# A change to a kernel

A Trainium2 kernel in raw Bass. Each change is traced through the code before it is run; then its result is given, and at the end why.

## The inputs

From the reference program:

~~~python
D_MODEL = 1024
BATCH = 1
SEQ = 512
DEPTH = 1
DEC_BATCH = 8
DEC_SEQ = 1
PAST_LEN = 4096
PAGE_SIZE = 128
CHUNK = 128
A_HEADS = 8
A_HEAD_DIM = D_MODEL // A_HEADS
A_WIDTH = A_HEADS * A_HEAD_DIM
B_HEAD_DIM = 64
B_HEADS = D_MODEL // B_HEAD_DIM
B_WIDTH = B_HEADS * B_HEAD_DIM
W_LORA = 64
A_LORA = 64
G_LORA = 128
SHIFT_WIDTH = 3 * B_WIDTH + W_LORA + A_LORA + G_LORA
OFF_U = 0
OFF_V = A_WIDTH
OFF_SHIFT = 2 * A_WIDTH
OFF_GATE_A = OFF_SHIFT + SHIFT_WIDTH
OFF_GATE_B = OFF_GATE_A + D_MODEL
IN_COLS = OFF_GATE_B + D_MODEL
N_GROUPS = 4
EXPERTS_PER_GROUP = 8
N_EXPERTS = N_GROUPS * EXPERTS_PER_GROUP
TOP_K = 2
D_EXPERT = 256
RMS_EPS = 1e-6
LN_EPS = 1e-5
GN_EPS = 64e-5
kernel_name = 'hybrid_sgu_rwkv7_hmoe_step'
~~~

The reference program's inputs, by name, type and shape:

~~~text
x_prompt: float32 [1, 512, 1024]
x_sample: float32 [8, 1, 1024]
state_wkv: float32 [1, 8, 16, 64, 64]
state_shift: float32 [1, 8, 3328]
norm_mix_w: float32 [1, 1024]
w_in: float32 [1, 1024, 7424]
sgu_ln_w: float32 [1, 8, 128]
sgu_ln_b: float32 [1, 8, 128]
sgu_w_s: float32 [1, 8, 128, 128]
sgu_b: float32 [1, 8, 128]
rwkv_mu: float32 [1, 3328]
w_lora_up: float32 [1, 64, 1024]
w_bias: float32 [1, 1024]
a_lora_up: float32 [1, 64, 1024]
a_bias: float32 [1, 1024]
g_lora_up: float32 [1, 128, 1024]
k_k: float32 [1, 1024]
k_a: float32 [1, 1024]
r_k: float32 [1, 16, 64]
lnx_w: float32 [1, 16, 64]
lnx_b: float32 [1, 16, 64]
proj_a: float32 [1, 1024, 1024]
proj_b: float32 [1, 1024, 1024]
w_out: float32 [1, 1024, 1024]
norm_ffn_w: float32 [1, 1024]
router_group: float32 [1, 1024, 4]
router_group_bias: float32 [1, 4]
router_expert: float32 [1, 1024, 32]
router_expert_bias: float32 [1, 32]
moe_w_gate: float32 [1, 32, 1024, 256]
moe_w_up: float32 [1, 32, 1024, 256]
moe_w_down: float32 [1, 32, 256, 1024]
norm_final_w: float32 [1024]
~~~

## The kernel

This version passes the check below. Parts that the changes do not touch are left out, as marked.

~~~python
import math
from contextlib import ExitStack
import concourse.bass as bass
from concourse import mybir
F32 = mybir.dt.float32
I32 = mybir.dt.int32
ALU = mybir.AluOpType
ACT = mybir.ActivationFunctionType
AX = mybir.AxisListType
P = 128
D = 1024
NK = D // P
TP = 512
TS = 8
T = TP + TS
TH = T // 2
NT = TP // P
# ... lines 18 to 23 left out
LEVELS = (2, 4, 8, 16, 32)
# ... lines 25 to 30 left out
NE = 32
NG = 4
EG = NE // NG
DE = 256
CAP = P // 2
SLOTS = 7
SPARE = 26 % SLOTS
EXTRA = 2 * T // CAP
BLOCKS = NE + EXTRA
LISTS = BLOCKS + 4
# ... lines 41 to 45 left out
class Steps:
    def __init__(self, eng, sem, base=0):
        self.eng, self.sem, self.n, self.base = eng, sem, 0, base
    def did(self, ins):
        ins.then_inc(self.sem, 1)
        self.n += 1
    def wait(self):
        self.eng.wait_ge(self.sem, self.base + self.n)
# ... lines 54 to 65 left out
        step.did(eng.scalar_tensor_tensor(out=t, in0=t, scalar=-0.5, in1=x, op0=ALU.mult, op1=ALU.mult))
        step.wait()
        step.did(eng.scalar_tensor_tensor(out=y, in0=t, scalar=1.5, in1=y, op0=ALU.add, op1=ALU.mult))
# ... lines 69 to 74 left out
    start, rows = VEC[name]
    return m.vecs[:, start:start + rows]
def open_phase(nc):
    ctx, sems = ExitStack(), []
    def sem(name):
        sems.append(nc.alloc_semaphore(name))
        return sems[-1]
# ... lines 82 to 85 left out
    return ctx, (lambda n, s, d=F32: ctx.enter_context(nc.sbuf_tensor(n, s, d))), \
# ... lines 87 to 90 left out
        step.did(eng.affine_select(out=view, in_=view, compare_op=op, fill=fill, base=base,
                                   pattern=pattern, channel_multiplier=cm))
# ... lines 93 to 107 left out
        rows = m.causal[HD * half:HD * (half + 1), :]
# ... lines 109 to 127 left out
def phase_tokens(nc, m, a):
    ctx, sb, ps, sem = open_phase(nc)
    with ctx:
        x = sb("x_tok", [P, NT + 1, D])
        sq = sb("x_sq", [P, D])
        rows = sb("vec_rows", [P, P])
        shift_rows = sb("shift_rows", [TS, SHIFT])
        ms = sb("x_ms", [P, NT + 1])
        rstd = sb("x_rstd", [P, NT + 1])
        half = sb("x_half", [P, NT + 1])
        wide = sb("wide_levels", [P, 1 + len(LEVELS), P])
# ... lines 139 to 141 left out
        pss = ps("ps_s", [P, 512])
        s_x = [sem(f"t_x{j}") for j in range(NT + 1)]
        s_vec, s_shift, s_sq, s_ms, s_rstd, s_scaled, s_xt, s_xe, s_zero = \
# ... lines 145 to 170 left out
        def _(eng):
# ... lines 172 to 184 left out
            for j in range(NT + 1):
                n = P if j < NT else TS
                for h in range(2):
                    eng.wait_ge(s_xt, 2 * j + h + 1)
                    w = vec(m, "norm_mix_w")[:, 4 * h:4 * h + 4].unsqueeze(2).to_broadcast([P, 4, n])
                    src = psx[:, 2 * (j % 2) + h, 0:4 * n].rearrange("p (k t) -> p k t", t=n)
# ... lines 191 to 215 left out
    step.did(eng.scalar_tensor_tensor(out=out, in0=diff[:, :], scalar=mu, in1=cols[:, 1:T + 1],
                                      op0=ALU.mult, op1=ALU.add))
# ... lines 218 to 226 left out
def phase_lora_inputs(nc, m, a):
    ctx, sb, ps, sem = open_phase(nc)
    with ctx:
# ... lines 230 to 238 left out
        s_w = [sem("l_w0"), sem("l_w1")]
        s_p, s_e, s_step, s_xs, s_t = (sem("l_" + n) for n in ("p", "e", "step", "xs", "t"))
# ... lines 241 to 294 left out
def phase_rkv(nc, m, a):
    ctx, sb, ps, sem = open_phase(nc)
    with ctx:
# ... lines 298 to 311 left out
        pss = ps("rk_pss", [P, 2, 512])
        s_w = [sem("r_w0"), sem("r_w1")]
# ... lines 314 to 457 left out
def phase_chunks(nc, m, a):
    ctx, sb, ps, sem = open_phase(nc)
    with ctx:
# ... lines 461 to 475 left out
        bank = [[ps(f"ck_b{g}{n}", [P, 512]) for n in range(4)] for g in range(G)]
        s_step, s_init, s_px, s_pi, s_ar, s_bk, s_v2, s_fin, s_sto, s_out, s_l_free = \
# ... lines 478 to 480 left out
        s_eo, s_tb, s_nt, s_w, s_xz, s_rhs, s_u, s_y, s_s = \
# ... lines 482 to 517 left out
        def _(eng):
# ... lines 519 to 528 left out
            for c in range(NC):
# ... lines 530 to 583 left out
                for g in range(G):
# ... lines 585 to 592 left out
                    for n in range(GP):
                        p = g * GP + n
                        eng.matmul(b64(b[2])[lo, n, :], wv[:, p, 0, :], L[:, p, 0, CH:P], start=(n == 0), stop=False,
                                   skip_group_check=True)
                        last = eng.matmul(b64(b[3])[hi, n, :], wv[:, p, 1, :], L[:, p, 1, CH:P], start=(n == 0), stop=False,
                                          skip_group_check=True)
# ... lines 599 to 604 left out
                for g in range(G):
# ... lines 606 to 612 left out
                    for n in range(GP):
                        p = g * GP + n
                        eng.matmul(b64(b[2])[lo, n, :], wv[lo, p, 0, :], mb[lo, p, CH:P], start=False, stop=True,
                                   skip_group_check=True)
                        last = eng.matmul(b64(b[3])[hi, n, :], wv[hi, p, 1, :], mb[hi, p, CH:P], start=False, stop=True,
                                          skip_group_check=True)
# ... lines 619 to 626 left out
        def _(eng):
# ... lines 628 to 647 left out
            with eng.Fori(0, NC) as c:
# ... lines 649 to 669 left out
                for g in range(G):
                    eng.wait_ge(s_u[g], c + 1)
                    eng.activation(wv[lo, grp(g), 0, :], b64(bank[g][1])[lo], ACT.Copy).then_inc(s_u_e[g], 1)
                for g in range(G):
                    eng.wait_ge(s_y[g], c + 1)
                    y = m.r[:, grp(g), bass.ds(c * CH, CH)]
                    eng.activation(y[lo], b64(bank[g][2])[lo], ACT.Copy).then_inc(s_y_e[g], 1)
                    eng.activation(y[hi], b64(bank[g][3])[hi], ACT.Copy).then_inc(s_y_e[g], 1)
                    eng.wait_ge(s_st[g], c + 2)
                    eng.activation(wv[lo, grp(g), 0, :], st[lo, grp(g), :], ACT.Copy).then_inc(s_s0[g], 1)
            for g in range(G):
                eng.wait_ge(s_fin, g + 1)
                eng.activation(sto[:, grp(g), :], b4(bank[g][2])[0:HD], ACT.Copy).then_inc(s_sto, 1)
        @block.vector
        def _(eng):
# ... lines 685 to 687 left out
            step.wait()
# ... lines 689 to 703 left out
            with eng.Fori(0, NC) as c:
# ... lines 705 to 721 left out
                for lv in range(NL):
                    for g in range(G):
                        eng.wait_ge(s_w[g], c * NL + lv + 1)
# ... lines 725 to 733 left out
                for g in range(G):
# ... lines 735 to 737 left out
                    body.wait()
# ... lines 739 to 774 left out
def phase_gating(nc, m, a):
    ctx, sb, ps, sem = open_phase(nc)
    with ctx:
# ... lines 778 to 787 left out
        rstd = sb("uv_rstd", [P, NT + 1])
# ... lines 789 to 794 left out
        pst = ps("uv_pst", [P, 512])
        psx = ps("uv_psx", [P, 512])
        psw = ps("uv_psw", [P, 512])
        pss = ps("uv_pss", [P, 512])
        (s_row, s_pv, s_pu, s_gv, s_gu, s_t, s_ve, s_rs, s_vn, s_sp, s_ya, s_step, s_zero, s_vns, s_cv) = \
            (sem("u_" + n) for n in ("row", "pv", "pu", "gv", "gu", "t", "ve", "rs", "vn", "sp", "ya", "step", "zero",
                                     "vns", "cv"))
        block = ctx.enter_context(nc.Block())
        row = lambda ap: ap.rearrange("l h d -> l (h d)").partition_broadcast(P).rearrange("p l d -> p (l d)")
        @block.sync
        def _(eng):
            for t, src in ((lnw, a["sgu_ln_w"]), (lnb, a["sgu_ln_b"]), (sbias, a["sgu_b"])):
                eng.dma_start(t[:, :], row(src)).then_inc(s_row, 16)
# ... lines 808 to 819 left out
        def _(eng):
# ... lines 821 to 824 left out
            def turn_v(h):
# ... lines 826 to 829 left out
                eng.transpose(psx[0:TS, 0:P], gv[:, TP:T], m.ident[:, :]).then_inc(s_t, 1)
# ... lines 831 to 861 left out
        def _(eng):
            eng.memset(mv[:, :, :], 1.0).then_inc(s_zero, 1)
            eng.wait_ge(s_zero, 1)
# ... lines 865 to 867 left out
            with eng.Fori(0, NP // 2) as i:
                body = Steps(eng, s_step, i * GATING_STEPS)
                for x in range(2):
                    h = i * 2 + x
                    hs = bass.ds(h * P, P)
                    eng.wait_ge(s_t, h + 1)
                    for c in range(NT + 1):
                        n = P if c < NT else TS
                        src = pst[:, c * P:(c + 1) * P] if c < NT else psx[0:TS, 0:P]
                        body.did(eng.bn_stats(st[0:n, c, :], src))
                    body.wait()
# ... lines 879 to 882 left out
                    body.wait()
# ... lines 884 to 886 left out
                    for c in range(NT + 1):
                        n = P if c < NT else TS
                        src = pst[:, c * P:(c + 1) * P] if c < NT else psx[0:TS, 0:P]
# ... lines 890 to 895 left out
                    body.wait()
# ... lines 897 to 899 left out
                    body.wait()
# ... lines 901 to 903 left out
                    body.wait()
# ... lines 905 to 911 left out
                    body.wait()
# ... lines 913 to 921 left out
def phase_merge(nc, m, a):
    ctx, sb, ps, sem = open_phase(nc)
    with ctx:
# ... lines 925 to 927 left out
        sq = sb("mg_sq", [P, 2, TP])
# ... lines 929 to 943 left out
        (s_gl, s_pg, s_g, s_pp, s_mg, s_m, s_yc, s_sq, s_v, s_var, s_l, s_og, s_ln, s_rs, s_yb, s_step) = \
            (sem("m_" + n) for n in ("gl", "pg", "g", "pp", "mg", "m", "yc", "sq", "v", "var", "l", "og", "ln", "rs",
                                     "yb", "step"))
        (s_ys, s_yst, s_ysr, s_ms, s_ycs, s_sqs, s_vs, s_vars, s_lns, s_rss, s_ybs, s_pool, s_sdone, s_cv) = \
            (sem("m_" + n) for n in ("ys", "yst", "ysr", "ms", "ycs", "sqs", "vs", "vars", "lns", "rss", "ybs",
# ... lines 949 to 961 left out
        def _(eng):
            eng.dma_start(gl[:, :], a["g_lora_up"][0]).then_inc(s_gl, 16)
            for n in range(4, 2 * NP):
                if n == 15:
# ... lines 966 to 969 left out
                    eng.dma_start(m.w_lo[:, :].rearrange("p (k c) -> p k c", c=D),
                                  a["w_out"][0, 0:NK // 2 * P].rearrange("(k p) c -> p k c", p=P)).then_inc(m.s_w_out, 16)
# ... lines 972 to 975 left out
        def _(eng):
# ... lines 977 to 982 left out
            for n in range(2 * NP):
# ... lines 984 to 987 left out
                for p in pairs(n):
                    if p >= 2:
                        eng.wait_ge(s_var, p - 1)
                    eng.matmul(psn[p % 2][:, :], m.headones[:, :], m.r[:, p, 0:TP], start=True, stop=True).then_inc(s_m, 1)
# ... lines 992 to 1010 left out
                for p in pairs(n):
                    eng.wait_ge(s_sq, p + 1)
                    eng.matmul(psn[p % 2][:, :], m.headones[:, :], sq[:, p % 2, :], start=True, stop=True).then_inc(s_v, 1)
                if pairs(n):
                    lora(2 * n + 1)
                if n == 5:
                    eng.wait_ge(s_ysr, 1)
                    eng.matmul(by_pair(psn[1]), m.headones[:, :], y_sample, start=True, stop=True).then_inc(s_ms, 1)
        @block.scalar
        def _(eng):
            for n in range(2 * NP):
# ... lines 1022 to 1025 left out
                for p in pairs(n):
# ... lines 1027 to 1029 left out
                    eng.activation(sq[:, p % 2, :], m.r[:, p, 0:TP], ACT.Square).then_inc(s_sq, 1)
                for p in pairs(n):
                    eng.wait_ge(s_l, p + 1)
                    eng.activation(split(og[:, p, :]), halves(psl), ACT.Copy).then_inc(s_og, 1)
# ... lines 1034 to 1040 left out
                if n == 5:
                    eng.wait_ge(s_ycs, 1)
                    eng.activation(sqs[:, :, :], y_sample, ACT.Square).then_inc(s_sqs, 1)
# ... lines 1044 to 1049 left out
        def _(eng):
            step = Steps(eng, s_step)
            def do(ins):
                step.did(ins)
                step.wait()
# ... lines 1055 to 1073 left out
            def normed(p):
                y = m.r[:, p, 0:TP]
                do(eng.scalar_tensor_tensor(out=y, in0=y, scalar=math.sqrt(HD), in1=var[:, p // 2 % 2, p % 2],
                                            op0=ALU.mult, op1=ALU.mult))
                do(eng.scalar_tensor_tensor(out=y, in0=y, scalar=vec(m, "lnx_w")[:, p:p + 1], in1=m.bonus[:, p, 0:TP],
                                            op0=ALU.mult, op1=ALU.add))
                eng.scalar_tensor_tensor(out=y, in0=y, scalar=vec(m, "lnx_b")[:, p:p + 1], in1=og[:, p, 0:TP],
                                         op0=ALU.add, op1=ALU.mult).then_inc(s_yb, 1)
            for n in range(2 * NP):
# ... lines 1083 to 1097 left out
                if n == 7:
                    eng.wait_ge(s_rss, 1)
                    row = [P, NP, TS]
                    do(eng.scalar_tensor_tensor(out=y_sample, in0=y_sample, scalar=math.sqrt(HD), in1=vars_[:, :, :],
                                                op0=ALU.mult, op1=ALU.mult))
                    do(eng.tensor_tensor(y_sample, y_sample, vec(m, "lnx_w").unsqueeze(2).to_broadcast(row), ALU.mult))
                    do(eng.tensor_tensor(y_sample, y_sample, m.bonus[:, :, TP:T], ALU.add))
                    do(eng.tensor_tensor(y_sample, y_sample, vec(m, "lnx_b").unsqueeze(2).to_broadcast(row), ALU.add))
                    eng.tensor_tensor(y_sample, y_sample, og[:, :, TP:T], ALU.mult).then_inc(s_ybs, 1)
                eng.wait_ge(s_pp, n + 1)
                eng.wait_ge(s_g, n + 1)
                if n < NP:
                    eng.tensor_tensor(split(m.mg[:, n, :]), halves(psp), split(g[:, :]), ALU.mult).then_inc(s_mg, 1)
                else:
                    eng.tensor_tensor(split(t[:, :]), halves(psp), split(g[:, :]), ALU.mult).then_inc(s_mg, 1)
                    eng.wait_ge(s_mg, n + 1)
                    do(eng.tensor_tensor(m.mg[:, n - NP, :], t[:, :], m.mg[:, n - NP, :], ALU.add))
# ... lines 1115 to 1119 left out
                if n == 5:
                    eng.wait_ge(s_ms, 1)
# ... lines 1122 to 1127 left out
        def _(eng):
            eng.wait_ge(s_ybs, 1)
            step = Steps(eng, s_pool)
            def do(ins):
                step.did(ins)
                step.wait()
            step.did(eng.tensor_tensor(m.S[:, :, :], m.S[:, :, :], over_i(wd), ALU.mult))
            do(eng.tensor_tensor(T1, over_j(sa[:, :]), over_i(b), ALU.mult))
            do(eng.tensor_tensor(m.S[:, :, :], m.S[:, :, :], T1, ALU.add))
            do(eng.tensor_tensor(T1, over_j(v), over_i(k), ALU.mult))
# ... lines 1138 to 1145 stand in the diff
def phase_residual(nc, m, a):
    ctx, sb, ps, sem = open_phase(nc)
    with ctx:
        x2 = sb("rs_x2", [P, NT + 1, D])
        w_hi = sb("rs_w", [P, NK // 2, D])
        rt = sb("rs_rt", [P, NK, NG + NE])
        rb = sb("rs_rb", [P, NG + NE])
        gf = sb("rs_gf", [P, D])
        xn = sb("rs_xn", [P, 2, D])
        xnT = sb("rs_xnT", [P, NK, T])
        ms = sb("rs_ms", [P, NT + 1])
        rstd = sb("rs_rstd", [P, NT + 1])
# ... lines 1158 to 1171 stand in the diff
            eng.dma_start(w_hi[:, :, :], a["w_out"][0, NK // 2 * P:D].rearrange("(k p) c -> p k c", p=P)).then_inc(s_w, 16)
            for j in range(NT):
# ... lines 1174 to 1279 stand in the diff
    ctx, sb, ps, sem = open_phase(nc)
    NTT = NT + 1
    with ctx:
        mx = sb("ro_mx", [P, NTT])
        pr = sb("ro_pr", [P, NE])
        g_oh = sb("ro_goh", [P, NTT, NG])
        gx = sb("ro_gx", [P, NTT, NG])
        q4 = sb("ro_q4", [P, NTT, NG])
# ... lines 1288 to 1299 left out
        nth = sb("ro_nth", [P, EXTRA])
# ... lines 1301 to 1307 left out
        xg = sb("ex_xg", [P, 2, D])
        xgT = sb("ex_xgT", [P, 2, NK, P])
        sg = sb("ex_sg", [P, 2, P])
        hT = sb("ex_hT", [P, 2, DE // P, CAP])
# ... lines 1312 to 1318 left out
        psr = ps("ro_ps", [P, 512])
        pst = ps("ex_pst", [P, 2, 512])
        psg = [ps(f"ex_psg{n}", [P, 512]) for n in range(2)]
        psh = ps("ex_psh", [P, 512])
        psd = [ps(f"ex_psd{n}", [P, 512]) for n in range(2)]
        (s_step, s_io, s_d, s_x, s_m, s_pc, s_val, s_pos, s_sc, s_e, s_passes) = \
            (sem("g_" + n) for n in ("step", "io", "d", "x", "m", "pc", "val", "pos", "sc", "e", "passes"))
        s_in = [sem(f"e_x{n}") for n in range(2)]
        s_y = [sem(f"e_y{n}") for n in range(2)]
        (s_idx, s_t, s_te, s_gu, s_sg, s_h, s_ht, s_hte, s_down, s_yo, s_xz, s_list, s_now, s_gate, s_gu_free, s_d_free) = \
            (sem("e_" + n) for n in ("idx", "t", "te", "gu", "sg", "h", "ht", "hte", "d", "yo", "xz", "list", "now", "gate",
# ... lines 1330 to 1337 left out
        def _(eng):
# ... lines 1339 to 1342 left out
            for rows in halves_of:
                eng.dma_start(idx_all[rows, :, :], m.d_table.rearrange("(s n) c -> s n c", s=CAP)).then_inc(s_idx, 16)
# ... lines 1345 to 1356 left out
            for j, r in enumerate(rows_of):
                eng.dma_start(m.x2[0:r, j, :], m.d_x2[j * P:j * P + r, :]).then_inc(m.s_x2, 16)
            eng.dma_start(m.gain[:, :], a["norm_final_w"].partition_broadcast(P)).then_inc(m.s_x2, 16)
        @code.gpsimd
        def _(eng):
            eng.iota(pr[:, :], [[-1, NE]], base=NE, channel_multiplier=0, allow_small_or_imprecise_dtypes=True).then_inc(s_io, 1)
            eng.iota(nth[:, :], [[1, EXTRA]], base=0, channel_multiplier=0, allow_small_or_imprecise_dtypes=True).then_inc(s_io, 1)
# ... lines 1364 to 1369 left out
            eng.wait_ge(s_xz, 2)
# ... lines 1371 to 1387 left out
            for j in range(NE // 2):
                eng.wait_ge(s_t, j + 1)
# ... lines 1390 to 1395 left out
            with eng.Fori(0, n) as q:
                eng.wait_ge(s_now, q * 2 + 1)
                eng.sem_inc(s_gate, 1)
                eng.indirect_dma_start(out=xg[0:CAP, 0, :], out_offset=None, in_=m.d_tok,
                                       in_offset=bass.IndirectOffsetOnAxis(ap=gidx_now[0:CAP, 0:1], axis=0),
# ... lines 1401 to 1409 left out
        def _(eng):
            eng.wait_ge(s_m, 1)
            def ranks(first, last):
                return psr[:, first * NE:last * NE].rearrange("p (t e) -> p t e", e=NE)
            eng.matmul(ranks(0, NT), m.below[:, :], member[:, 0:NT, :], start=True, stop=False, skip_group_check=True)
            eng.matmul(ranks(NT, NTT), m.below[0:TS, :], member[0:TS, NT:NTT, :], start=False, stop=False, skip_group_check=True)
            eng.matmul(ranks(NTT, NTT + 1), m.ones[0:TS, :], member[0:TS, NT:NTT, :], start=False, stop=False,
                       skip_group_check=True)
            for j in range(NT):
                last = eng.matmul(ranks(j + 1, NTT + 1), m.ones[:, :],
                                  member[:, j, :].unsqueeze(1).to_broadcast([P, NTT - j, NE]),
                                  start=False, stop=(j == NT - 1), skip_group_check=True)
            last.then_inc(s_pc, 1)
            def turn(at):
                for kk in range(NK):
                    last = eng.transpose(pst[:, kk // 4, (kk % 4) * P:(kk % 4 + 1) * P], xg[:, at, kk * P:(kk + 1) * P],
# ... lines 1426 to 1432 stand in the diff
                                          xgT[:, at, kk, slots], w[:, kk, :, h, :], start=(kk == 0), stop=(kk == NK - 1))
                last.then_inc(s_gu, 1)
            def turn_h(out):
                eng.transpose(psh[:, 0:P], sg[:, out, :], m.ident[:, :]).then_inc(s_ht, 1)
            def down(x, out):
                for kk in range(DE // P):
                    for h, rows in enumerate(halves_of):
                        last = eng.matmul(psd[out][rows, :], hT[:, out, kk, :], m.wd[x][:, kk, h * 512:(h + 1) * 512],
                                          start=(kk == 0), stop=(kk == DE // P - 1))
                last.then_inc(s_down, 1)
            def turn_pair(j):
                eng.wait_ge(s_in[j % 2], 16 * (j // 2 + 1))
                if j:
                    eng.wait_ge(s_te, 2 * j)
                turn(j % 2)
# ... lines 1448 to 1454 left out
            for k in range(NE):
                eng.wait_ge(s_te, 2 * (k // 2) + 2)
                eng.wait_ge(m.s_gate_up[k % SLOTS], 32 * (k // SLOTS + 1))
# ... lines 1458 to 1470 left out
            with eng.Fori(0, n) as q:
                eng.wait_ge(s_te, q * 2 + (NE + 2))
                eng.wait_ge(m.s_gate_up[SPARE], q * 32 + 160)
# ... lines 1474 to 1483 left out
                turn(0)
        @code.scalar
        def _(eng):
# ... lines 1487 to 1490 left out
            def rows(at):
                eng.activation(xgT[:, at, 0:4, :], pst[:, 0, :].rearrange("p (k s) -> p k s", s=P), ACT.Copy).then_inc(s_te, 1)
            def silu(out):
                eng.activation(sg[:, out, :], psg[out][:, 0:P], ACT.Silu).then_inc(s_sg, 1)
            def hidden(out):
                eng.activation(hT[:, out, :, :], psh[:, 0:P].rearrange("p (k s) -> p k s", s=CAP), ACT.Copy).then_inc(s_hte, 1)
            eng.wait_ge(s_t, 1)
            rows(0)
            for k in range(NE):
# ... lines 1500 to 1503 left out
                if k % 2 == 0:
                    eng.wait_ge(s_t, k // 2 + 2)
# ... lines 1506 to 1509 left out
            with eng.Fori(0, n) as q:
# ... lines 1511 to 1515 left out
                eng.wait_ge(s_t, q + (NE // 2 + 2))
                rows(0)
        @code.vector
        def _(eng):
            step = Steps(eng, s_step)
            def do(ins):
                step.did(ins)
                step.wait()
            def first_max(src, width, best, out, scratch):
                full = [P, NTT, width]
                do(eng.tensor_reduce(best, src, AX.X, ALU.max))
                do(eng.tensor_tensor(scratch, src, best.unsqueeze(2).to_broadcast(full), ALU.is_ge))
# ... lines 1528 to 1533 stand in the diff
            do(eng.tensor_scalar(q4[:, :, :], g_oh[:, :, :], -1.0, 3e38, ALU.add, ALU.mult))
            do(eng.tensor_tensor(masked.rearrange("p t (g e) -> p t g e", g=NG),
                                 m.logits[:, :, NG:NG + NE].rearrange("p t (g e) -> p t g e", g=NG),
                                 q4[:, :, :].unsqueeze(3).to_broadcast([P, NTT, NG, EG]), ALU.add))
            first_max(masked, NE, top[:, 0, :], oh[:, 0], q32)
            do(eng.scalar_tensor_tensor(out=masked, in0=oh[:, 0], scalar=-3e38, in1=masked, op0=ALU.mult, op1=ALU.add))
            first_max(masked, NE, top[:, 1, :], oh[:, 1], q32)
            do(eng.tensor_tensor(member[:, :, :], oh[:, 0], oh[:, 1], ALU.add))
# ... lines 1542 to 1548 stand in the diff
            do(eng.tensor_copy(block, rank))
            step.did(eng.tensor_scalar(need[:, :], need[:, :], CAP.bit_length() - 1, None, ALU.logical_shift_right))
            do(eng.tensor_scalar(block, block, CAP.bit_length() - 1, None, ALU.logical_shift_right))
            do(eng.tensor_scalar(extra[:, :], need[:, :], -1.0, 0.0, ALU.add, ALU.max))
# ... lines 1553 to 1558 left out
            do(eng.scalar_tensor_tensor(out=slot, in0=rank, scalar=float(LISTS), in1=over, op0=ALU.mult, op1=ALU.add))
            do(eng.scalar_tensor_tensor(out=slot, in0=block, scalar=float(1 - CAP * LISTS), in1=slot, op0=ALU.mult, op1=ALU.add))
            do(eng.tensor_tensor(slot, slot, base[:, :].unsqueeze(1).to_broadcast([P, NTT, NE]), ALU.add))
            do(eng.tensor_tensor(placed, oh[:, :, :, :], slot.unsqueeze(1).to_broadcast([P, 2, NTT, NE]), ALU.mult))
# ... lines 1563 to 1569 stand in the diff
            do(eng.tensor_scalar(m.block_expert[:, :], owner[:, :], float(NE - 1), None, ALU.min))
            do(eng.tensor_scalar(m.passes[:, 0:1], end[:, NE - 1:NE], 1.0, None, ALU.max))
            eng.sem_inc(s_passes, 1)
            eng.wait_ge(s_x, 2)
# ... lines 1574 to 1578 left out
            for half, rows in enumerate(halves_of):
                eng.tensor_copy(gidx[rows, :], idx_all[rows, half:NE + 2:2, 0]).then_inc(s_list, 1)
            for half, rows in enumerate(halves_of):
                eng.tensor_copy(sidx[rows, :], idx_all[rows, :, 1 + half]).then_inc(s_list, 1)
            def rows(at):
                eng.tensor_copy(xgT[:, at, 4:8, :], pst[:, 1, :].rearrange("p (k s) -> p k s", s=P)).then_inc(s_te, 1)
# ... lines 1585 to 1595 left out
            eng.wait_ge(s_t, 1)
            rows(0)
            for k in range(NE):
                eng.wait_ge(s_sg, k + 1)
                product(k % 2)
                if k % 2 == 0:
                    eng.wait_ge(s_t, k // 2 + 2)
# ... lines 1603 to 1607 left out
            with eng.Fori(0, n) as q:
                eng.tensor_copy(gidx_now[0:CAP, :], idx_all[0:CAP, bass.ds(q + (NE + 1), 1), 0]).then_inc(s_now, 1)
# ... lines 1610 to 1613 left out
                eng.tensor_copy(sidx_now[:, :], sidx[:, bass.ds(q + NE, 1)]).then_inc(s_now, 1)
                result(0)
                eng.sem_inc(s_d_free, 1)
                eng.wait_ge(s_t, q + (NE // 2 + 2))
                rows(0)
def phase_final(nc, m, a):
    ctx, sb, ps, sem = open_phase(nc)
    with ctx:
        x2 = m.x2
        y = sb("fi_y", [P, NT + 1, 2, D])
        gf = m.gain
        ms = sb("fi_ms", [P, NT + 1])
        rstd = sb("fi_rstd", [P, NT + 1])
        half = sb("fi_half", [P, NT + 1])
        sq = sb("fi_sq", [P, 2, D])
        s_y = [sem(f"f_y{j}") for j in range(NT + 1)]
        s_x, s_sq, s_ms, s_rs, s_o, s_out, s_zero, s_step = \
            (sem("f_" + n) for n in ("x", "sq", "ms", "rs", "o", "out", "zero", "step"))
        rows = [P] * NT + [TS]
        block = ctx.enter_context(nc.Block())
        @block.sync
        def _(eng):
            for j, n in enumerate(rows):
                eng.dma_start(y[0:n, j], m.d_y2.rearrange("(c t h) d -> t c (h d)", c=2, h=2)[j * P:j * P + n]).then_inc(s_y[j], 16)
            for j, n in enumerate(rows):
                eng.wait_ge(s_o, j + 1)
                dst = a["y_prompt"][0, j * P:(j + 1) * P, :] if j < NT else a["y_sample"][:, 0, :]
                eng.dma_start(dst, x2[0:n, j, :]).then_inc(s_out, 16)
            eng.wait_ge(s_out, 16 * (NT + 1))
        @block.vector
        def _(eng):
            step = Steps(eng, s_step)
            eng.memset(ms[:, :], 1.0).then_inc(s_zero, 1)
            eng.wait_ge(m.s_x2, 16 * (NT + 2))
            for j, n in enumerate(rows):
# ... lines 1649 to 1651 left out
                step.wait()
                eng.scalar_tensor_tensor(out=x2[0:n, j, :], in0=y[0:n, j, 1, :], scalar=m.weight[0:n, 1, j:j + 1],
                                         in1=x2[0:n, j, :], op0=ALU.mult, op1=ALU.add).then_inc(s_x, 1)
            eng.wait_ge(s_sq, NT + 1)
            eng.tensor_scalar(ms[:, :], ms[:, :], 1.0 / D, RMS_EPS, ALU.mult, ALU.add).then_inc(s_ms, 1)
            eng.wait_ge(s_ms, 1)
            rsqrt(eng, Steps(eng, s_rs), rstd[:, :], ms[:, :], half[:, :])
            for j, n in enumerate(rows):
                eng.scalar_tensor_tensor(out=x2[0:n, j, :], in0=x2[0:n, j, :], scalar=rstd[0:n, j:j + 1], in1=gf[0:n, :],
                                         op0=ALU.mult, op1=ALU.mult).then_inc(s_o, 1)
        @block.scalar
        def _(eng):
            eng.wait_ge(s_zero, 1)
            for j, n in enumerate(rows):
                eng.wait_ge(s_x, j + 1)
                if j >= 2:
                    eng.wait_ge(s_sq, j - 1)
                eng.activation(sq[0:n, j % 2, :], x2[0:n, j, :], ACT.Square, accum_out=ms[0:n, j:j + 1]).then_inc(s_sq, 1)
INPUTS = ('x_prompt', 'x_sample', 'state_wkv', 'state_shift', 'norm_mix_w', 'w_in', 'sgu_ln_w', 'sgu_ln_b', 'sgu_w_s',
          'sgu_b', 'rwkv_mu', 'w_lora_up', 'w_bias', 'a_lora_up', 'a_bias', 'g_lora_up', 'k_k', 'k_a', 'r_k', 'lnx_w',
          'lnx_b', 'proj_a', 'proj_b', 'w_out', 'norm_ffn_w', 'router_group', 'router_group_bias', 'router_expert',
          'router_expert_bias', 'moe_w_gate', 'moe_w_up', 'moe_w_down', 'norm_final_w')
OUTPUTS = (("y_prompt", (1, TP, D)), ("y_sample", (TS, 1, D)), ("new_wkv_prompt", (1, 1, 2 * NP, HD, HD)),
# ... lines 1675 to 1678 left out
def build(nc, a):
# ... lines 1680 to 1682 left out
    m.d_tok = nc.dram_tensor("d_tok", (T, D), F32, kind="Internal").ap()
    m.d_x2 = nc.dram_tensor("d_x2", (T, D), F32, kind="Internal").ap()
    m.d_table = nc.dram_tensor("d_table", (LISTS * CAP, 4), I32, kind="Internal").ap()
    m.d_y2 = nc.dram_tensor("d_y2", (4 * T, D // 2), F32, kind="Internal").ap()
    def scope(side="left"):
        ctx = ExitStack()
        return ctx, lambda name, shape, dt=F32: ctx.enter_context(nc.sbuf_tensor(name, shape, dt, side=side))
    whole, sb = scope()
    with whole:
# ... lines 1692 to 1694 left out
        m.s_x2 = whole.enter_context(nc.semaphore("s_x2"))
        m.s_w_out = whole.enter_context(nc.semaphore("s_w_out"))
        m.s_gate_up = [whole.enter_context(nc.semaphore(f"s_gate_up{x}")) for x in range(SLOTS)]
# ... lines 1698 to 1707 left out
        m.logits = sb("logits", [P, NT + 1, NG + NE])
        m.weight = sb("weight", [P, 2, NT + 1])
        m.passes = sb("passes", [P, 2], I32)
# ... lines 1711 to 1717 stand in the diff
            m.gate_in = sb("gate_in", [P, T])
            m.sv = sb("sv", [P, 6, HD])
            m.wst = sb("wst", [P, NP, P])
            m.w00 = sb("w00", [P, NP])
            rwkv, sb = scope()
            with rwkv:
# ... lines 1724 to 1729 left out
                m.w_uv = right("w_uv", [P, 2, 2, NK, P])
                phase_chunks(nc, m, a)
            m.ya = mixer.enter_context(nc.sbuf_tensor("ya", [P, NP, T], F32))
            m.S = mixer.enter_context(nc.sbuf_tensor("S", [P, HD, HD], F32))
            m.w_merge = mixer.enter_context(nc.sbuf_tensor("w_merge", [P, 4, 2, NK, P], F32))
# ... lines 1735 to 1737 left out
            m.mg = right("mg", [P, NP, T])
            m.w_lo = right("w_lo", [P, NK // 2 * D])
            m.w_out_lo = m.w_lo[:, :].rearrange("p (k c) -> p k c", c=D)
            phase_merge(nc, m, a)
        late, sb = scope()
        with late:
# ... lines 1744 to 1750 stand in the diff
            phase_residual(nc, m, a)
            merged.close()
            tail = expert_slot(4, sb)
            m.x2 = tail[:, 0:(NT + 1) * D].rearrange("p (j d) -> p j d", d=D)
# ... lines 1755 to 1775 left out
~~~

## The check

Each version is built for the chip and then run in the instruction-level simulator with its race detector on. The run must end, and the outputs must be finite and agree with the reference within bounds. A version can fail by a data race, a semaphore race, a deadlock, NaN or inf, wrong values, a read of memory that it has not written, or a refusal by the build. The simulator fills memory that was never written with NaN and refuses most reads of bytes that still belong to an earlier tile.

## Change 1, to the kernel above

~~~diff
--- before.py
+++ after.py
@@ -1138,8 +1138,8 @@
             eng.tensor_tensor(m.S[:, :, :], m.S[:, :, :], T1, ALU.add).then_inc(s_sdone, 1)
 def load_gate_up(eng, m, a, x, expert):
     for n, src in enumerate((a["moe_w_gate"], a["moe_w_up"])):
-        eng.dma_start(m.wgu[x][:, :, n * DE:(n + 1) * DE],
-                      src[0, bass.ds(expert, 1)].rearrange("a (k p) f -> p (a k) f", p=P)).then_inc(m.s_gate_up[x], 16)
+        eng.dma_start(m.wgu[x][:, n], src[0, bass.ds(expert, 1)].rearrange("a (p k) f -> p (a k) f", p=P))\
+           .then_inc(m.s_gate_up[x], 16)
 def load_down(eng, m, a, x, expert):
     eng.dma_start(m.wd[x][:, :, :], a["moe_w_down"][0, bass.ds(expert, 1)].rearrange("a (k p) c -> p (a k) c", p=P))\
        .then_inc(m.s_down[x], 16)
@@ -1158,14 +1158,17 @@
         half = sb("rs_half", [P, NT + 1])
         fill = sb("rs_fill", [P, 4 * LISTS * CAP // P], I32)
         pso = [ps(f"rs_pso{n}", [P, 2, 512]) for n in range(2)]
+        pss = ps("rs_pss", [P, 512])
         pst = ps("rs_pst", [P, 2, 512])
         psr = ps("rs_psr", [P, 512])
         s_x = [sem(f"o_in{j}") for j in range(NT + 1)]
         s_tok = [sem(f"o_tok{n}") for n in range(2)]
-        (s_w, s_rt, s_o, s_x2, s_sq, s_ms, s_xn, s_t, s_te, s_r, s_lg, s_zero, s_fill, s_tab, s_step) = \
-            (sem("o_" + n) for n in ("w", "rt", "o", "x2", "sq", "ms", "xn", "t", "te", "r", "lg",
+        (s_w, s_rt, s_o, s_os, s_x2, s_sq, s_ms, s_xn, s_t, s_te, s_te2, s_r, s_lg, s_zero, s_fill, s_tab, s_step) = \
+            (sem("o_" + n) for n in ("w", "rt", "o", "os", "x2", "sq", "ms", "xn", "t", "te", "te2", "r", "lg",
                                      "zero", "fill", "tab", "step"))
-        rows = [P] * NT + [TS]
+        size = [P] * NT + [TS]
+        order = (0, NT, 1, 2, 3)
+        turn_of = {j: i for i, j in enumerate(order)}
         block = ctx.enter_context(nc.Block())
         @block.sync
         def _(eng):
@@ -1174,106 +1177,175 @@
                 eng.dma_start(x2[:, j, :], a["x_prompt"][0, j * P:(j + 1) * P, :]).then_inc(s_x[j], 16)
             eng.dma_start(x2[0:TS, NT, :], a["x_sample"][:, 0, :]).then_inc(s_x[NT], 16)
             eng.dma_start(gf[:, :], a["norm_ffn_w"].partition_broadcast(P).rearrange("p l d -> p (l d)")).then_inc(s_rt, 16)
-            eng.dma_start(rt[:, :, 0:NG], a["router_group"][0].rearrange("(k p) c -> p k c", p=P)).then_inc(s_rt, 16)
-            eng.dma_start(rt[:, :, NG:NG + NE], a["router_expert"][0].rearrange("(k p) c -> p k c", p=P)).then_inc(s_rt, 16)
+            eng.dma_start(rt[:, :, 0:NG], a["router_group"][0].rearrange("(p k) c -> p k c", p=P)).then_inc(s_rt, 16)
+            eng.dma_start(rt[:, :, NG:NG + NE], a["router_expert"][0].rearrange("(p k) c -> p k c", p=P)).then_inc(s_rt, 16)
             eng.dma_start(rb[:, 0:NG], a["router_group_bias"].partition_broadcast(P).rearrange("p l d -> p (l d)"))\
                .then_inc(s_rt, 16)
             eng.dma_start(rb[:, NG:NG + NE], a["router_expert_bias"].partition_broadcast(P).rearrange("p l d -> p (l d)"))\
                .then_inc(s_rt, 16)
+            eng.wait_ge(s_fill, 1)
+            eng.dma_start(m.d_table.rearrange("(p n) c -> p (n c)", p=P), fill[:, :]).then_inc(s_tab, 16)
             for x in range(4):
                 load_gate_up(eng, m, a, x, x)
-            for x in range(4):
                 load_down(eng, m, a, x, x)
-            eng.wait_ge(s_fill, 1)
-            eng.dma_start(m.d_table.rearrange("(p n) c -> p (n c)", p=P), fill[:, :]).then_inc(s_tab, 16)
-            for j, n in enumerate(rows):
-                eng.wait_ge(s_xn, j + 1)
-                eng.dma_start(m.d_tok[j * P:j * P + n, :], xn[0:n, j % 2, :]).then_inc(s_tok[j % 2], 16)
-            for j, n in enumerate(rows):
+            for i, j in enumerate(order):
+                n = size[j]
+                eng.wait_ge(s_xn, i + 1)
+                eng.dma_start(m.d_tok[j * P:j * P + n, :], xn[0:n, i % 2, :]).then_inc(s_tok[i % 2], 16)
                 eng.dma_start(m.d_x2[j * P:j * P + n, :], x2[0:n, j, :]).then_inc(s_tab, 16)
             eng.wait_ge(s_tab, 16 * (NT + 2))
-            for n in range(2):
-                eng.wait_ge(s_tok[n], 16 * ((NT + 2 - n) // 2))
+            for b in range(2):
+                eng.wait_ge(s_tok[b], 16 * ((NT + 2 - b) // 2))
         @block.gpsimd
         def _(eng):
             eng.memset(fill[:, :], NOBODY).then_inc(s_fill, 1)
         @block.tensor
         def _(eng):
-            def out_rows(j, n):
+            def out_rows(j):
                 if j >= 2:
-                    eng.wait_ge(s_x2, j - 1)
+                    eng.wait_ge(s_x2, turn_of[j - 2] + 1)
                 for part, w in enumerate((m.w_out_lo, w_hi)):
                     if j == 0 and part == 1:
                         eng.wait_ge(s_w, 16)
                     for h in range(2):
                         for k in range(NK // 2):
-                            last = eng.matmul(pso[j % 2][0:n, h, :], m.mg[:, part * NK // 2 + k, j * P:j * P + n],
+                            last = eng.matmul(pso[j % 2][:, h, :], m.mg[:, part * NK // 2 + k, j * P:(j + 1) * P],
                                               w[:, k, h * 512:(h + 1) * 512],
                                               start=(part == 0 and k == 0), stop=(part == 1 and k == NK // 2 - 1))
                 last.then_inc(s_o, 1)
-            def turn(j, n):
-                eng.wait_ge(s_xn, j + 1)
+            def out_sample():
+                for part, w in enumerate((m.w_out_lo, w_hi)):
+                    for k in range(NK // 2):
+                        for q in range(4):
+                            last = eng.matmul(pss[32 * q:32 * q + TS, 0:256], m.mg[:, part * NK // 2 + k, TP:T],
+                                              w[:, k, q * 256:(q + 1) * 256], start=(part == 0 and k == 0),
+                                              stop=(part == 1 and k == NK // 2 - 1), tile_position=(0, 32 * q),
+                                              skip_group_check=True)
+                last.then_inc(s_os, 1)
+            def turn(j):
+                i, n = turn_of[j], size[j]
+                eng.wait_ge(s_xn, i + 1)
                 for h in range(2):
-                    if j:
-                        eng.wait_ge(s_te, 2 * (j - 1) + h + 1)
+                    if i:
+                        eng.wait_ge((s_te, s_te2)[h], i)
                     for k in range(4):
-                        last = eng.transpose(pst[:, h, k * n:(k + 1) * n], xn[0:n, j % 2, (4 * h + k) * P:(4 * h + k + 1) * P],
+                        last = eng.transpose(pst[:, h, k * n:(k + 1) * n], xn[0:n, i % 2, (4 * h + k) * P:(4 * h + k + 1) * P],
                                              m.ident[0:n, 0:n])
                     last.then_inc(s_t, 1)
+            def scores(j):
+                i, n = turn_of[j], size[j]
+                eng.wait_ge(s_te, i + 1)
+                eng.wait_ge(s_te2, i + 1)
+                out = (pss if j == NT - 1 else psr)[0:n, j * (NG + NE):(j + 1) * (NG + NE)]
+                for k in range(NK):
+                    last = eng.matmul(out, xnT[:, k, j * P:j * P + n], rt[:, k, :],
+                                      start=(k == 0), stop=(k == NK - 1))
+                last.then_inc(s_r, 1)
             eng.wait_ge(m.s_w_out, 16)
-            for j, n in enumerate(rows):
-                out_rows(j, n)
-                if j:
-                    turn(j - 1, P)
-            turn(NT, TS)
+            out_rows(0)
+            out_sample()
+            out_rows(1)
+            turn(0)
+            out_rows(2)
+            turn(NT)
             eng.wait_ge(s_rt, 80)
-            for j, n in enumerate(rows):
-                eng.wait_ge(s_te, 2 * j + 2)
-                for k in range(NK):
-                    last = eng.matmul(psr[0:n, j * (NG + NE):(j + 1) * (NG + NE)], xnT[:, k, j * P:j * P + n], rt[:, k, :],
-                                      start=(k == 0), stop=(k == NK - 1))
-            last.then_inc(s_r, 1)
+            scores(0)
+            turn(1)
+            out_rows(3)
+            turn(2)
+            scores(NT)
+            scores(1)
+            scores(2)
+            turn(3)
+            scores(3)
         @block.scalar
         def _(eng):
             eng.wait_ge(s_zero, 1)
-            for j, n in enumerate(rows):
-                eng.wait_ge(s_x2, j + 1)
-                if j >= 2:
-                    eng.wait_ge(s_t, 2 * (j - 1))
-                    eng.wait_ge(s_tok[j % 2], 16 * (j // 2))
-                eng.activation(xn[0:n, j % 2, :], x2[0:n, j, :], ACT.Square, accum_out=ms[0:n, j:j + 1]).then_inc(s_sq, 1)
+            def square(j):
+                i, n = turn_of[j], size[j]
+                eng.wait_ge(s_x2, i + 1)
+                if i >= 2:
+                    eng.wait_ge(s_t, 2 * (i - 1))
+                    eng.wait_ge(s_tok[i % 2], 16 * (i // 2))
+                eng.activation(xn[0:n, i % 2, :], x2[0:n, j, :], ACT.Square, accum_out=ms[0:n, j:j + 1]).then_inc(s_sq, 1)
+            def evacuate(j):
+                i, n = turn_of[j], size[j]
+                eng.wait_ge(s_t, 2 * i + 2)
+                eng.activation(xnT[:, 4:8, j * P:j * P + n], pst[:, 1, 0:4 * n].rearrange("p (k t) -> p k t", t=n), ACT.Copy)\
+                   .then_inc(s_te2, 1)
+            square(0)
+            square(NT)
+            evacuate(0)
+            square(1)
+            evacuate(NT)
+            square(2)
+            evacuate(1)
+            evacuate(2)
+            square(3)
+            evacuate(3)
         @block.vector
         def _(eng):
             eng.memset(ms[:, :], 1.0)
             eng.memset(m.logits[:, :, :], 0.0).then_inc(s_zero, 1)
             step = Steps(eng, s_step)
-            def add(j, n):
+            def add(j):
                 eng.wait_ge(s_x[j], 16)
-                eng.wait_ge(s_o, j + 1)
-                row = x2[0:n, j, :].rearrange("p (h c) -> p h c", h=2)
-                eng.tensor_tensor(row, pso[j % 2][0:n], row, ALU.add).then_inc(s_x2, 1)
-            def evacuate(j, n):
-                for h in range(2):
-                    eng.wait_ge(s_t, 2 * j + h + 1)
-                    eng.tensor_copy(xnT[:, 4 * h:4 * h + 4, j * P:j * P + n],
-                                    pst[:, h, 0:4 * n].rearrange("p (k t) -> p k t", t=n)).then_inc(s_te, 1)
-            eng.wait_ge(s_rt, 80)
-            for j, n in enumerate(rows):
-                add(j, n)
-                eng.wait_ge(s_sq, j + 1)
+                if j < NT:
+                    eng.wait_ge(s_o, j + 1)
+                    row = x2[:, j, :].rearrange("p (h c) -> p h c", h=2)
+                    eng.tensor_tensor(row, pso[j % 2][:, :, :], row, ALU.add).then_inc(s_x2, 1)
+                else:
+                    eng.wait_ge(s_os, 1)
+                    for q in range(4):
+                        row = x2[0:TS, NT, q * 256:(q + 1) * 256]
+                        last = eng.tensor_tensor(row, pss[32 * q:32 * q + TS, 0:256], row, ALU.add)
+                        if q < 3:
+                            step.did(last)
+                    last.then_inc(s_x2, 1)
+                    step.wait()
+            def normed(j):
+                i, n = turn_of[j], size[j]
+                eng.wait_ge(s_sq, i + 1)
                 col = slice(j, j + 1)
                 eng.tensor_scalar(ms[:, col], ms[:, col], 1.0 / D, RMS_EPS, ALU.mult, ALU.add).then_inc(s_ms, 1)
-                eng.wait_ge(s_ms, j + 1)
+                eng.wait_ge(s_ms, i + 1)
                 rsqrt(eng, step, rstd[:, col], ms[:, col], half[:, col])
-                eng.scalar_tensor_tensor(out=xn[0:n, j % 2, :], in0=x2[0:n, j, :], scalar=rstd[0:n, j:j + 1],
-                                         in1=gf[0:n, :], op0=ALU.mult, op1=ALU.mult).then_inc(s_xn, 1)
-                if j:
-                    evacuate(j - 1, P)
-            evacuate(NT, TS)
-            eng.wait_ge(s_r, 1)
-            for j, n in enumerate(rows):
-                eng.tensor_tensor(m.logits[0:n, j, :], psr[0:n, j * (NG + NE):(j + 1) * (NG + NE)], rb[0:n, :], ALU.add)\
-                   .then_inc(s_lg, 1)
+                eng.scalar_tensor_tensor(out=xn[0:n, i % 2, :].rearrange("s (k p) -> s p k", p=P),
+                                         in0=x2[0:n, j, :].rearrange("s (p k) -> s p k", k=NK), scalar=rstd[0:n, j:j + 1],
+                                         in1=gf[0:n, :].rearrange("s (p k) -> s p k", k=NK),
+                                         op0=ALU.mult, op1=ALU.mult).then_inc(s_xn, 1)
+            def evacuate(j):
+                i, n = turn_of[j], size[j]
+                eng.wait_ge(s_t, 2 * i + 1)
+                eng.tensor_copy(xnT[:, 0:4, j * P:j * P + n], pst[:, 0, 0:4 * n].rearrange("p (k t) -> p k t", t=n))\
+                   .then_inc(s_te, 1)
+            def biased(j):
+                n = size[j]
+                src = (pss if j == NT - 1 else psr)[0:n, j * (NG + NE):(j + 1) * (NG + NE)]
+                eng.tensor_tensor(m.logits[0:n, j, :], src, rb[0:n, :], ALU.add).then_inc(s_lg, 1)
+            add(0)
+            eng.wait_ge(s_rt, 80)
+            normed(0)
+            add(NT)
+            normed(NT)
+            add(1)
+            evacuate(0)
+            normed(1)
+            add(2)
+            evacuate(NT)
+            normed(2)
+            evacuate(1)
+            add(3)
+            evacuate(2)
+            normed(3)
+            evacuate(3)
+            eng.wait_ge(s_r, NT)
+            biased(0)
+            biased(1)
+            biased(2)
+            biased(NT)
+            eng.wait_ge(s_r, NT + 1)
+            biased(NT - 1)
 NOBODY = 1 << 20
 NOBODY = 1 << 20
 def phase_experts(nc, m, a):
@@ -1426,7 +1498,7 @@
                                          m.ident[:, :])
                 last.then_inc(s_t, 1)
             def gate_up(x, at, slots, out):
-                w = m.wgu[x].rearrange("p k (n h f) -> p k n h f", n=2, h=2)
+                w = m.wgu[x].rearrange("p n k (h f) -> p k n h f", h=2)
                 for kk in range(NK):
                     for h, rows in enumerate(halves_of):
                         last = eng.matmul(psg[out][rows, 0:DE].rearrange("s (n f) -> s n f", n=2),
@@ -1528,6 +1600,7 @@
                 do(eng.tensor_tensor(scratch, scratch, pr[:, NE - width:NE].unsqueeze(1).to_broadcast(full), ALU.mult))
                 do(eng.tensor_reduce(mx[:, :], scratch, AX.X, ALU.max))
                 do(eng.tensor_tensor(out, scratch, mx[:, :].unsqueeze(2).to_broadcast(full), ALU.is_equal))
+            eng.memset(xg[:, 0, :], 0.0).then_inc(s_xz, 1)
             eng.wait_ge(s_io, 3)
             gl = m.logits[:, :, 0:NG]
             first_max(gl, NG, pg[:, :], g_oh[:, :, :], q4[:, :, :])
@@ -1542,7 +1615,7 @@
             eng.sem_inc(s_m, 1)
             eng.tensor_tensor(gx[:, :, :], gl, pg[:, :].unsqueeze(2).to_broadcast([P, NTT, NG]), ALU.subtract).then_inc(s_d, 1)
             eng.tensor_tensor(top[:, 1, :], top[:, 1, :], top[:, 0, :], ALU.subtract).then_inc(s_e, 1)
-            eng.memset(xg[:, 0, :], 0.0).then_inc(s_xz, 1)
+            eng.memset(xg[:, 1, :], 0.0).then_inc(s_xz, 1)
             eng.wait_ge(s_pc, 1)
             rank = psr[:, 0:NTT * NE].rearrange("p (t e) -> p t e", e=NE)
             step.did(eng.tensor_scalar(need[:, :], psr[:, NTT * NE:(NTT + 1) * NE], float(CAP - 1), None, ALU.add))
@@ -1563,7 +1636,6 @@
             do(eng.tensor_reduce(ssum[:, :, :], placed, AX.X, ALU.add))
             do(eng.tensor_copy(pos[:, :, :], ssum[:, :, :]))
             eng.sem_inc(s_pos, 1)
-            eng.memset(xg[:, 1, :], 0.0).then_inc(s_xz, 1)
             do(eng.tensor_tensor(past[:, :, :], end[:, :].unsqueeze(1).to_broadcast([P, EXTRA, NE]),
                                  nth[:, :].unsqueeze(2).to_broadcast([P, EXTRA, NE]), ALU.is_le))
             do(eng.tensor_reduce(owner[:, :], past[:, :, :], AX.X, ALU.add))
@@ -1711,7 +1783,7 @@
         m.block_expert = sb("block_expert", [P, EXTRA], I32)
         wide = [sb(n, [P, NK * T]) for n in ("xT", "bonus_all", "r_all")]
         m.xT, m.bonus, m.r = (t.rearrange("p (k t) -> p k t", t=T) for t in wide)
-        m.wgu = [t[:, 0:NK * 2 * DE].rearrange("p (k f) -> p k f", f=2 * DE) for t in wide]
+        m.wgu = [t[:, 0:NK * 2 * DE].rearrange("p (n k f) -> p n k f", n=2, f=DE) for t in wide]
         mixer, sb = scope()
         with mixer:
             m.lora_in = sb("lora_in", [P, T])
@@ -1744,7 +1816,7 @@
             m.wd = [sb(f"wd{x}", [P, DE // P, D]) for x in range(3)]
             def expert_slot(x, sb):
                 both = sb(f"w_expert{x}", [P, 6 * D])
-                m.wgu.append(both[:, 0:4 * D].rearrange("p (k f) -> p k f", f=2 * DE))
+                m.wgu.append(both[:, 0:4 * D].rearrange("p (n k f) -> p n k f", n=2, f=DE))
                 m.wd.append(both[:, 4 * D:6 * D].rearrange("p (k c) -> p k c", c=D))
                 return both
             expert_slot(3, sb)
~~~

### Trace

1. Hunks in order.
 - `load_gate_up`: `wgu[x]` becomes [P, n, k, f], and the weight rows are split `(p k)` instead of `(k p)`.
 - `phase_residual` names: new bank `pss`, new semaphores `s_os` and `s_te2`, `size`, `order = (0, NT, 1, 2, 3)`, `turn_of`.
 - Sync: router loads in `(p k)`, table store moved first, token stores in the new order with `d_x2` stores interleaved.
 - Tensor: `out_sample` in four column tiles, reordered `turn`, per-tile `scores`.
 - Scalar: squares, plus evacuation of `pst[:, 1]`.
 - Vector: new order, permuted `xn` write, `biased`.
 - `phase_experts`: `w` view changed, `xg` memsets moved earlier.
 - `build`: `m.wgu` views are four-dimensional.

2. Does every consumer see the same permutation? `normed` writes `xn` viewed `"s (k p) -> s p k"` from `x2` viewed `"s (p k) -> s p k"`, so column k*128+p holds feature p*8+k. `gf` uses the same split. The transpose of chunk k puts feature p*8+k at partition p of `xnT[:, k]`. `rt` loaded by `"(p k) c -> p k c"` has row p*8+k at [p, k], so the router agrees. `d_tok` stores the permuted rows, `turn(at)` transposes chunk kk of `xg`, and `w[:, kk, :, h, :]` holds rows p*8+kk. `d_x2` is stored from `x2`, unpermuted, for the final sum. Each contraction pairs like with like.

3. Shapes. `wgu[x][:, n]` is [128, 8, 256], and the source is [128, 8, 256]. Both views take 2*8*256 = 4096 columns, inside `NK*T` = 4160 and inside `4*D`. `"p n k (h f) -> p k n h f"` gives [128, 2, 128] per (kk, h), matching the unchanged output view. One question: `(a k)` now joins strides 262144 and 2048, where the old split had 32768*8 = 262144 and merged exactly. Since `bass.ds(expert, 1)` makes a of length 1, its stride addresses nothing; whether the builder's rearrange insists on mergeable strides for a unit dimension is not printed. This is a residual risk, not a finding.

4. PSUM space: `pso` takes 2*2 banks, `pss` 1, `pst` 2, `psr` 1, which is 8 of 8. It fits.

5. `out_sample`: M = 8 and output partitions start at 0, 32, 64, 96, with `tile_position=(0, 32 * q)` equal to the output start. Four groups are open at once in one bank, each starting with `start`. The Trainium skill's PSUM page says the bits are cleared per bank and quadrant, and groups in different quadrants are independent, so no partial sum is lost. Different column tiles may write one bank together; here all share row tile 0. `w_hi` is guarded by the earlier `eng.wait_ge(s_w, 16)` in `out_rows(0)`. The output is 256 fp32, half a bank.

6. `add(NT)`: one PSUM and one SBUF input, so the two-SBUF-input quadrant rule does not apply. Four ops write disjoint columns. The last increments `s_x2`; the first three increment `s_step` and `step.wait()` covers them. Could Square read the first three too early after `s_x2` >= 2? ScalarE and VectorE queues are strict FIFO, and the unchanged `memset(ms)` followed by an increment only on the logits memset depends on the same in-order finish. The fourth add is the one signalled, so it closes.

7. Reuse of `pss`: `scores(3)` waits `s_te` >= 5, from vector work after `normed(NT)`, which waited `s_sq` >= 2, which needs `s_x2` >= 2. The sample reads are done. `biased(0), (1), (2), (NT)` wait `s_r` >= 4, which is scores 0, NT, 1, 2; the fifth score goes to `pss` while they read `psr`, a different bank. `biased(NT - 1)` waits 5. In `psr` each group finishes before the next `start`, and a clear removes bits, not data.

8. Semaphore values. `s_x2`: add 0→1, NT→2, 1→3, 2→4, 3→5. `out_rows(2)` waits turn_of[0]+1 = 1, `out_rows(3)` waits turn_of[1]+1 = 3, the right occupants of `pso`. `turn` i waits `s_te` and `s_te2` >= i; both engines evacuate in `order`. Bank 0 of `pst` is read by vector only, bank 1 by scalar only. `square` for i = 2 waits `s_t` >= 2 and `s_tok[0]` >= 16; i = 3 waits 4 and `s_tok[1]` >= 16; i = 4 waits 6 and `s_tok[0]` >= 32. Those are the reader transposes and stores of the slot's previous tile. Each slot's next store follows that wait through `s_sq` and `s_xn`, so no two stores share a semaphore in flight. Final totals: 48, 32, and `s_tab` 16*6 for one fill and five `x2` stores.

9. Deadlock walk. out 0 → add 0 → square 0 → normed 0. Tensor does sample, out 1, turn 0 (`s_t`=2), out 2. Vector does add NT, normed NT, add 1, evacuate 0; scalar evacuates 0 and squares 1. Turn NT gives `s_t`=4, and `scores(0)` runs. Vector does normed 1, add 2, evacuate NT; scalar evacuates NT, squares 2. Turn 1 gives 6, then out 3. Vector does normed 2, evacuate 1, add 3; scalar evacuates 1. Turn 2 gives 8; both evacuate 2, scalar squares 3, normed 3 follows. Scores NT, 1, 2, then turn 3 gives 10, then the last evacuations and `scores(3)`. Every wait is met. Sync waits `s_fill` first, which gpsimd raises with no wait.

10. Moved memsets: `xg[:, 0]` then `xg[:, 1]` still raise `s_xz` twice, and the printed gpsimd line `eng.wait_ge(s_xz, 2)` still needs both. Other lines of that phase are left out; the printed ones show no user of `xg` before that wait.

11. `xnT` halves: scalar writes k 4 to 7, vector k 0 to 3; `scores` waits both `s_te` and `s_te2` at i+1. `rt` is covered by `s_rt` >= 80, five loads of 16.

12. Weighing: no race, cycle or mismatch follows from the printed lines. The riskiest new access is `scores(NT - 1)` writing over the sample sums in `pss`, closed by `eng.wait_ge(s_te, i + 1)` through `normed(NT)`. What remains is a possible build refusal over the unit-dimension grouping or the 32-column tiles. The forecast is that the version will pass.

Verdict before the run: it passes the check (chance of passing: 85 in 100).

### Result

The version passed the check. It also gave the right result on a Trainium2 chip.

## Why change 1 passed

A near version failed with a data race:

~~~text
PsumBankConflict: PSUM bank conflict (core 0): PE WRITE(rs_psr) and the earlier DVE READ(rs_psr) both use PSUM bank 7, partitions 0-31, and nothing orders them: the earlier instruction is DVE instruction #974 and engine PE is only synchronized with DVE instructions through #970.
Prior Instruction I-7096 : DVE TensorTensor wait:S[o_r]>=4 out=[dt.float32@logits_set+72:[[180, 128], [1, 36]]] in=[dt.float32@rs_psr_set+72:[[512, 128], [1, 36]], dt.float32@rs_rb_set:[[36, 128], [1, 36]]] op=AluOpType.add  update:S[o_lg]++1
[cut]
~~~

From that version to this one:

~~~diff
--- before.py
+++ after.py
@@ -1237,6 +1237,7 @@
                 eng.wait_ge(s_te, i + 1)
                 eng.wait_ge(s_te2, i + 1)
+                out = (pss if j == NT - 1 else psr)[0:n, j * (NG + NE):(j + 1) * (NG + NE)]
                 for k in range(NK):
-                    last = eng.matmul(psr[0:n, j * (NG + NE):(j + 1) * (NG + NE)], xnT[:, k, j * P:j * P + n], rt[:, k, :],
+                    last = eng.matmul(out, xnT[:, k, j * P:j * P + n], rt[:, k, :],
                                       start=(k == 0), stop=(k == NK - 1))
                 last.then_inc(s_r, 1)
@@ -1319,9 +1320,8 @@
                 eng.tensor_copy(xnT[:, 0:4, j * P:j * P + n], pst[:, 0, 0:4 * n].rearrange("p (k t) -> p k t", t=n))\
                    .then_inc(s_te, 1)
-            def biased(j, nth):
+            def biased(j):
                 n = size[j]
-                eng.wait_ge(s_r, nth)
-                eng.tensor_tensor(m.logits[0:n, j, :], psr[0:n, j * (NG + NE):(j + 1) * (NG + NE)], rb[0:n, :], ALU.add)\
-                   .then_inc(s_lg, 1)
+                src = (pss if j == NT - 1 else psr)[0:n, j * (NG + NE):(j + 1) * (NG + NE)]
+                eng.tensor_tensor(m.logits[0:n, j, :], src, rb[0:n, :], ALU.add).then_inc(s_lg, 1)
             add(0)
             eng.wait_ge(s_rt, 80)
@@ -1340,9 +1340,11 @@
             normed(3)
             evacuate(3)
-            biased(0, 1)
-            biased(NT, 2)
-            biased(1, 3)
-            biased(2, 4)
-            biased(3, 5)
+            eng.wait_ge(s_r, NT)
+            biased(0)
+            biased(1)
+            biased(2)
+            biased(NT)
+            eng.wait_ge(s_r, NT + 1)
+            biased(NT - 1)
 NOBODY = 1 << 20
 NOBODY = 1 << 20
~~~

The weakest place is the last score group. Tensor issues `scores(3)` right after `turn(3)`, and nothing makes it wait for `s_lg`, so vector may still be running its `biased` reads.

The line that keeps this right is `out = (pss if j == NT - 1 else psr)...`: the fifth group goes to `pss`, while `biased(0)`, `(1)`, `(2)` and `(NT)` read `psr`. `eng.wait_ge(s_r, NT + 1)` then holds `biased(NT - 1)` until that group ends.

In the near version all five groups wrote `psr`. Its message names a read with `wait:S[o_r]>=4` at logits offset 72 = 2*36, which is `biased(2, 4)`. The PE write to `rs_psr` is `scores(3)`, the only group left after the four that the read waited for. PE was ordered only through DVE #970, likely `evacuate(3)`, and #974 is the fourth instruction after it.

The rule comes from the message and from the Trainium skill's PSUM page: two engines in one bank and 32-partition quadrant must be ordered, even at different columns.

Reusing `pss` is safe, because `scores(3)` waits for `s_te` at 5, after vector has finished `normed(NT)` and so the sample reads.

The trace in hindsight. The forecast was right. Step 7 decided it: it put `scores(3)` in `pss` while the `biased` reads use `psr`, "a different bank".

One number in step 3 is false: "joins strides 262144 and 2048". After the `(p k)` split k steps one row, 256 elements; 2048 is the step of p. The result settles that doubt: the build accepts the grouping, and the 32-column tiles too.

Step 6 closed Square's early-read question partly by analogy with an unchanged memset, a guess. Step 10 rested on left-out lines. Step 8's "no two stores share a semaphore in flight" holds for `s_tok` only: the fill store and the five `d_x2` stores share `s_tab`, which is harmless because it is waited for only at its full total. The counts of steps 4 and 8 hold: 8 banks, 48, 32 and 96.

To carry over. When matmul groups sharing a PSUM bank and 32-partition quadrant are split so that another engine reads the early ones while later ones are issued, check that each later write is ordered after those reads or goes to another bank or quadrant; disjoint columns do not help.
